# A change to a kernel

A Trainium2 kernel in raw Bass. Each change is traced through the code before it is run; then its result is given, and at the end why.

## The inputs

From the reference program:

~~~python
D_MODEL = 1024
BATCH = 1
SEQ = 256
DEPTH = 1
POOL_WIDTH = 512
POOL_WINDOWS = (2, 4, 8, 16)
POOL_GROUPS = len(POOL_WINDOWS)
POOL_GROUP_WIDTH = POOL_WIDTH // POOL_GROUPS
N_HEADS = 8
HEAD_DIM = 64
ATTN_WIDTH = N_HEADS * HEAD_DIM
N_IDX_HEADS = 4
IDX_DIM = 64
IDX_SCALE = (IDX_DIM ** -0.5) * (N_IDX_HEADS ** -0.5)
ATTN_SCALE = HEAD_DIM ** -0.5
TOPK_MAX = 256
Q_BLOCK = 128
REL_BUCKETS = 32
REL_MAX_DIST = 128
N_BRANCHES = 2
N_EXPERTS = 32
TOP_K_EXPERTS = 4
D_FF = D_MODEL
SWIGLU_LIMIT = 7.0
SWIGLU_ALPHA = 1.702
RMS_EPS = 1e-5
NEG_BIG = -1e30
SPLIT_SIZES = (POOL_WIDTH, ATTN_WIDTH, ATTN_WIDTH, ATTN_WIDTH,
               N_IDX_HEADS * IDX_DIM, IDX_DIM, N_IDX_HEADS, N_BRANCHES * D_MODEL)
D_IN = sum(SPLIT_SIZES)
kernel_name = "hybrid_pool_dsa_gated_moe_block"
_drawn_inputs = setup_inputs
def setup_inputs(seed: int = 0) -> dict:
    key = jax.random.key(seed)
    ks = jax.random.split(key, 20)
    f32 = jnp.float32
    nrm = lambda k, shape, sc: jax.random.normal(k, shape, f32) * sc
    return {
        "x": nrm(ks[0], (BATCH, SEQ, D_MODEL), 1.0),
        "mix_norm": 1.0 + nrm(ks[1], (DEPTH, D_MODEL), 0.02),
        "w_in": nrm(ks[2], (DEPTH, D_MODEL, D_IN), D_MODEL ** -0.5),
        "pool_w": nrm(ks[3], (DEPTH, POOL_GROUPS, POOL_GROUP_WIDTH, POOL_GROUP_WIDTH), POOL_GROUP_WIDTH ** -0.5),
        "pool_scale": 1.0 + nrm(ks[4], (DEPTH, POOL_WIDTH), 0.1),
        "w_branch_pool": nrm(ks[5], (DEPTH, POOL_WIDTH, D_MODEL), POOL_WIDTH ** -0.5),
        "w_branch_attn": nrm(ks[6], (DEPTH, ATTN_WIDTH, D_MODEL), ATTN_WIDTH ** -0.5),
        "rel_bias": nrm(ks[7], (REL_BUCKETS, N_HEADS), 0.5),
        "w_out": nrm(ks[8], (DEPTH, D_MODEL, D_MODEL), D_MODEL ** -0.5),
        "ffn_norm": 1.0 + nrm(ks[9], (DEPTH, D_MODEL), 0.02),
        "w_router": nrm(ks[10], (DEPTH, D_MODEL, N_EXPERTS), D_MODEL ** -0.5),
        "b_router": nrm(ks[11], (DEPTH, N_EXPERTS), 0.01),
        "w1": nrm(ks[12], (DEPTH, N_EXPERTS, D_MODEL, 2 * D_FF), D_MODEL ** -0.5),
        "b1": nrm(ks[13], (DEPTH, N_EXPERTS, 2 * D_FF), 0.01),
        "w2": nrm(ks[14], (DEPTH, N_EXPERTS, D_FF, D_MODEL), D_FF ** -0.5),
        "b2": nrm(ks[15], (DEPTH, N_EXPERTS, D_MODEL), 0.01),
        "final_norm": 1.0 + nrm(ks[16], (D_MODEL,), 0.02),
    }
def setup_inputs(seed=0):
    import zlib
    import numpy as np
    out = dict(_drawn_inputs(seed))
    spreads = {}
    factors = {'b1': 8.0, 'b2': 8.0, 'final_norm': 2.854}
    for name, (base, spread) in spreads.items():
        noise = np.random.default_rng([zlib.crc32(name.encode()), seed]).standard_normal(out[name].shape)
        drawn = base * np.exp(spread * noise) if base else spread * noise
        out[name] = __import__('jax').numpy.asarray(drawn.astype(out[name].dtype))
    for name, factor in factors.items():
        out[name] = (out[name] * factor).astype(out[name].dtype)
    return out
~~~

## The kernel

This version passes the check below. Parts that the changes do not touch are left out, as marked.

~~~python
import concourse.bass as bass
from concourse import mybir
from contextlib import ExitStack
import math
import numpy as np
P = 128
SEQ, D = 256, 1024
TB = SEQ // P
KD = D // P
HALF = 512
POOL_WINDOWS = (2, 4, 8, 16)
NH, DH = 8, 64
NIH, DI = 4, 64
TOPK = SEQ // 4
BUCKETS, MAX_DIST = 32, 128
NE, TOPE = 32, 4
F = D
LIMIT, ALPHA, EPS = 7.0, 1.702, 1e-5
NEG_BIG = -1e30
MASKED, TAKEN = -3.0e38, -3.3e38
SLOTS = 64
# ... lines 22 to 26 left out
SLOT = 2048
FRING = 3
PIECE = SLOT // 2
# ... lines 30 to 33 left out
STEPS = 12
CHUNK = 2 * SLOT
CHUNKS = 6
PLACES = 10
GROUP = 4
GROUPS = NE // GROUP
PAIRS = NE // 2
QUADS = 4
TURNS = GROUP * STEPS // 4 // QUADS
FIRST = 2
K_ID, K_TRI, K_ONE, K_IOTA, K_FOLD, K_BAND = 0, 128, 256, 384, 448, 488
N_CONST = K_BAND + 12 * 128
R_MASK, R_COMB, R_COUNT = 5, 9, 11
def hybrid_block(nc, x, x_cols, w_idx, w_front, pool_w, pool_scale, rel_bias,
# ... lines 48 to 53 left out
    with ctx:
# ... lines 55 to 60 left out
        def at(name, off, n, dt=f32, parts=P):
            assert off + n <= floats, (name, off + n, floats)
            return nc.alloc_sbuf_tensor_at(name, [parts, n], dt, offset=base + 4 * off)[:, :]
# ... lines 64 to 69 left out
        ident, tri = cst[:, K_ID:K_ID + P], cst[:, K_TRI:K_TRI + P]
# ... lines 71 to 74 left out
        ysh = nc.alloc_sbuf_tensor_at("ysh", [P, D], f32r, offset=base + 4 * o_gffn)[:, :].rearrange("p (c n) -> p c n", c=2)
# ... lines 76 to 108 left out
        bg = at("bg", o1 + 2048, HALF, f32r)
        b2s = r1[0:2 * NE, 2560:3072]
        xgT = [r1[:, o:o + 1024].rearrange("p (k s) -> p k s", k=KD) for o in (3072, 4352)]
        gTh = at("gTh", o1 + 4096, SEQ, f32r)
        gTl = at("gTl", o1 + 7296, SEQ, f32r)
        gclip = r1[:, 5376:5888]
        act = r1[:, 5888:6400]
        actT = gclip
        assert o_xs - o_wr >= HALF
        ysl = [at("ysl0", o1 + 6400, HALF, f32r), at("ysl1", o_wr, HALF, f32r)]
# ... lines 119 to 121 left out
        iota_r = r1[:, 7232:7296]
        o_masks = top[0]
# ... lines 124 to 137 left out
        rep8 = rt[:, 176:192].rearrange("p (b e) -> p b e", b=2)
        emask = rt[:, 192:256].rearrange("p (b e) -> p b e", b=2)
        eexp = rt[:, 256:320].rearrange("p (b e) -> p b e", b=2)
        comb = rt[:, 320:386].rearrange("p (b e) -> p b e", b=2)
        posn = rt[:, 386:454].rearrange("p (b e) -> p b e", b=2)
        cmax = rt[0:1, 454:455]
        uclip = rt[:, 464:976]
        b1s = rt[:, 464:1488].rearrange("p (i n) -> p i n", i=2)
        pick = rt[:, 976:1232].rearrange("p (b s) -> p b s", b=TB)
        gpick = rt[:, 1232:1488].rearrange("p (b s) -> p b s", b=TB)
# ... lines 148 to 153 stand in the diff
        o_ring = top[0]
        ring = new("ring", FRING * SLOT).rearrange("p (r n) -> p r n", r=FRING)
        o_early = top[0]
        top[0] += 2 * CHUNK
        o_gates = top[0]
        gates = new("gates", TB * 2 * D).rearrange("p (i b c) -> p i b c", i=2, b=TB)
        skew = at("skew", o_gates, SEQ)[0:NH, :]
        xcm = at("xcm", o_gates + KD * SEQ - KD, KD + KD * SEQ)
        mcol, xc = xcm[:, 0:KD], xcm[:, KD:].rearrange("p (k t) -> p k t", k=KD)
        o_split = top[0]
# ... lines 164 to 171 left out
        bu = new("bu", HALF, f32r)
        bank = [ctx.enter_context(nc.psum_tensor(f"bank{i}", [P, HALF], f32)) for i in range(8)]
        GA, UA, GATHER, YT = bank[0:4]
# ... lines 175 to 178 left out
        chunk_loaded = [sem(f"chunk_loaded{i}") for i in range(PLACES)]
        quad_loaded = [sem(f"quad_loaded{i}") for i in range(QUADS)]
        chunks_used = sem("chunks_used")
# ... lines 182 to 212 left out
        counts_done = sem("counts_done")
        combT_done, combT_ready = sem("combT_done"), sem("combT_ready")
        count_ready = sem("count_ready")
        sel_ready = sem("sel_ready")
        pick_ready, gather_done, xgT_ready = sem("pick_ready"), sem("gather_done"), sem("xgT_ready")
        gpick_ready, gT_done, gT_ready = sem("gpick_ready"), sem("gT_done"), sem("gT_ready")
        gclip_ready, sig_ready, act_ready = sem("gclip_ready"), sem("sig_ready"), sem("act_ready")
        uclip_ready, gu_ready = sem("uclip_ready"), sem("gu_ready")
        actT_done, actT_ready = sem("actT_done"), sem("actT_ready")
        y_high, y_low, scattered = sem("y_high"), sem("y_low"), sem("scattered")
# ... lines 223 to 228 stand in the diff
        out_saved = sem("out_saved")
        END = FIRST * GROUP * CHUNKS
        first = [o_early, o_early + CHUNK, o_masks, o_gates, o_bias, o_bias + CHUNK, o_split, o_split + CHUNK, o_hT, o_xs]
        assert len(first) == PLACES and o_masks + SLOT == o3 and o_xs + SLOT == o1 and o_early == o_bias + 2 * CHUNK
        place = [at(f"place{i}", off, CHUNK) for i, off in enumerate(first)]
        quad = [at(f"quad{i}", o_bias + 2 * i * CHUNK, 2 * CHUNK) for i in range(QUADS)]
        order = [c % PLACES for c in range(END - 2 * QUADS)] + [0, 1, 4, 5, 3, 6, 7, 8]
        plan = []
        for c, i in enumerate(order):
            uses = [n for n in range(c) if order[n] == i]
            plan.append((i, len(uses) + 1, uses[-1] if uses else None))
        halves = plan[END - 2 * QUADS:]
        slots = [(first[halves[2 * n][0]] - o_bias) // (2 * CHUNK) for n in range(QUADS)]
        assert sorted(slots) == list(range(QUADS))
        for n, (i, _, _) in enumerate(halves):
# ... lines 244 to 252 left out
        def _(sp):
            def load(use, src, n):
                if use >= FRING:
                    sp.wait_ge(low_ready, 2 * (use - FRING) + 2)
                sp.dma_start(ring[:, use % FRING, 0:n], src).then_inc(ring_loaded[use % FRING], 16)
            def chunk(e, j, slot, loaded):
                sp.dma_start(slot, w12[e, j // 2, :, (j % 2) * CHUNK:(j % 2 + 1) * CHUNK]).then_inc(loaded, 16)
            for i in range(2):
                part = slice(i * (KD + 4 * SEQ), KD + 4 * (i + 1) * SEQ)
                sp.dma_start(xcm[:, part], x_cols[:, part]).then_inc(xc_loaded[i], 16)
                load(i, w_idx[i, :, :], 4 * N_IDX)
            sp.dma_start(cst, consts[:, 0:K_BAND]).then_inc(cst_loaded, 16)
            sp.dma_start(hot, bucket_hot).then_inc(table_loaded, 16)
            sp.dma_start(table, rel_bias).then_inc(table_loaded, 16)
            for b in range(TB):
                sp.dma_start(xs[:, b, :], x[b * P:(b + 1) * P, :]).then_inc(x_loaded[b], 16)
            for use in range(2, N_PIECES // 2):
                if use == 24:
                    sp.wait_ge(hmax_ready, 2 * NH)
                    sp.wait_ge(piece_used, P_BA)
# ... lines 273 to 286 left out
            for c in range(3, END):
                if c < PLACES:
                    for signal, n in former_use[c - 3]:
                        sp.wait_ge(signal, n)
                else:
                    sp.wait_ge(chunks_used, 2 * plan[c][2] + 2)
                chunk(c // CHUNKS, c % CHUNKS, place[plan[c][0]], chunk_loaded[plan[c][0]])
            def load_group(r, g):
                for c in range(TURNS * QUADS):
                    i = slots[c % QUADS]
                    sp.wait_ge(chunks_used, (r * NE + g * GROUP) * STEPS + 4 * (c - QUADS + 1))
# ... lines 298 to 315 stand in the diff
                with sp.Fori(1, ROUNDS) as r:
                    with sp.Fori(0, GROUPS) as g:
                        load_group(r, g)
            for b, c, ready, n in ((0, 1, out_ready, 1), (1, 1, h_ready, TB + 1),
                                   (1, 0, out_ready, 2), (0, 0, h_ready, TB + 2)):
                half = slice(c * HALF, (c + 1) * HALF)
                sp.wait_ge(ready, n)
                sp.dma_start(out[b * P:(b + 1) * P, half], hs[:, b, half]).then_inc(out_saved, 16)
            sp.wait_ge(out_saved, 16 * 4)
        @block.gpsimd
        def _(pool):
# ... lines 327 to 350 left out
            for n, q in enumerate(ORDER):
# ... lines 352 to 354 left out
                nc.gpsimd.tensor_tensor(m, m, gates[:, 1, q // 2, half], ALU.add).then_inc(merged, 1)
# ... lines 356 to 358 left out
            pool.wait_ge(chunks_used, gain_free)
            pool.dma_start(gfin, final_norm.partition_broadcast(P)).then_inc(gfin_loaded, 16)
        @block.scalar
        def _(a):
            def squares(i, order):
                for n, q in enumerate(order):
# ... lines 365 to 370 left out
                    else:
                        a.wait_ge(scattered, 4 * PAIRS - 3 + n)
# ... lines 373 to 376 left out
            def root(i, b):
                a.wait_ge(var_ready, 2 * i + b + 1)
                nc.scalar.activation(std[:, b:b + 1], var[:, b:b + 1], ACT.Sqrt, scale=1.0 / D).then_inc(std_ready, 1)
            def fetch_root_table():
                nc.scalar.activation(warm[:, 0:1], warm[:, 1:2], ACT.Sqrt)
            def high(n):
# ... lines 383 to 386 left out
                nc.scalar.activation(piece_cols(wh[n % LOOK], n), ring_piece(n), ACT.Copy).then_inc(high_ready, 1)
# ... lines 388 to 393 left out
            def merged_high(banks):
                for j in banks:
                    a.wait_ge(tp_done, j + 1)
                    nc.scalar.activation(hTh[:, 2 * j:2 * j + 2, :],
                                         bank[j][:, :].rearrange("p (k t) -> p k t", k=2), ACT.Copy).then_inc(tp_high, 1)
# ... lines 399 to 403 left out
            def indexer_relu():
                for b in range(TB):
# ... lines 406 to 412 left out
                    for r in range(2):
                        src = bank[4 + 2 * b + r][:, :].rearrange("p (j s) -> p j s", j=2)[:, :, 0:n]
                        nc.scalar.activation(relu[:, r, :, 0:n], src, ACT.Relu,
                                             scale=float(DI ** -0.5 * NIH ** -0.5)).then_inc(relu_ready, 1)
            def group_out(g):
                a.wait_ge(piece_used, P_Q + 4 * (g + 1))
                for b in range(2):
                    src = bank[2 * (g % 2) + b][:, :]
                    pair = src.rearrange("p (b t) -> p b t", b=2)
# ... lines 422 to 427 left out
                    else:
                        if g == 4:
                            a.wait_ge(row_saved, 16)
                        nc.scalar.activation(gates[:, (g - 4) // 2, b, HALF * (g % 2):HALF * (g % 2 + 1)], src, ACT.Copy,
                                             scale=rstd[:, b:b + 1]).then_inc(half_evac, 1)
# ... lines 433 to 438 left out
            def mixed_high():
                a.wait_ge(poolw_loaded, 32)
                for g in range(4):
                    a.wait_ge(pool_done, 2 + g // 2 + 1)
                    nc.scalar.activation(mixh[:, g, :], bank[4 + g // 2][:, (g % 2) * SEQ:(g % 2 + 1) * SEQ], ACT.Copy,
                                         scale=pscale[:, g:g + 1]).then_inc(mix_high, 1)
# ... lines 445 to 453 left out
            def probs_transposed(h):
# ... lines 455 to 457 left out
                nc.scalar.activation(pT[:, h % 2, :], bank[4][:, 0:384], ACT.Copy).then_inc(pT_ready, 1)
            def attended_high(pr):
                a.wait_ge(pv_done, 2 * pr + 2)
                nc.scalar.activation(atth[:, pr, :], bank[5][:, 0:SEQ], ACT.Copy).then_inc(att_high, 1)
# ... lines 462 to 498 left out
            nc.scalar.activation(bg, b1s[:, 0, :], ACT.Copy).then_inc(b1_high, 1)
            nc.scalar.activation(bu, b1s[:, 1, :], ACT.Copy).then_inc(b1_high, 1)
            fetch_root_table()
            squares(1, ORDER)
            for j in (2, 3):
                a.wait_ge(tp_done, 4 + j + 1)
                nc.scalar.activation(xT[:, 2 * j:2 * j + 2, :],
                                     bank[j][:, :].rearrange("p (k t) -> p k t", k=2), ACT.Copy).then_inc(tp_evac, 1)
            for b in range(TB):
                root(1, b)
            a.wait_ge(parts_done, 1)
            nc.scalar.activation(parts, bank[2][:, 0:SEQ], ACT.Copy).then_inc(parts_ready, 1)
            a.wait_ge(nlmax_ready, 1)
            for b in range(TB):
                nc.scalar.activation(eexp[:, b, :], lg[:, b, 0:NE], ACT.Exp, bias=nlmax[:, b:b + 1])\
                    .then_inc(eexp_ready, 1)
            def copy_xgT(halves, h, buffer):
# ... lines 516 to 544 stand in the diff
                nc.scalar.activation(combT[half, :], bank[3][0:NE, 0:SEQ], ACT.Copy).then_inc(combT_ready, 1)
# ... lines 546 to 555 stand in the diff
                    for h in range(2):
                        copy_xgT(r * (2 * PAIRS + 2) + h + 1, h, 0)
                    with a.Fori(0, GROUPS) as g:
                        expert_group(r, g)
                a.wait_ge(scattered, ROUNDS * 4 * PAIRS)
            fetch_root_table()
            squares(2, (0, 2, 1, 3))
            for b in range(TB):
                root(2, b)
            for b, c, n in ((0, 1, 3), (1, 0, 2)):
# ... lines 566 to 568 left out
                nc.scalar.activation(hs[:, b, half], hs[:, b, half], ACT.Copy, scale=rstd[:, b:b + 1])                    .then_inc(out_ready, 1)
        @block.vector
        def _(v):
            def square_sum(i, b, squares_needed):
                v.wait_ge(squares_ready, 4 * i + squares_needed)
                nc.vector.tensor_scalar(var[:, b:b + 1], sq[:, 2 * b:2 * b + 1], sq[:, 2 * b + 1:2 * b + 2], D * EPS,
                                        ALU.add, ALU.add).then_inc(var_ready, 1)
# ... lines 576 to 590 left out
            def keys_indexed():
                v.wait_ge(piece_used, P_Q)
                v.wait_ge(rbc_ready, 1)
                for half in (slice(0, DI), slice(DI, 2 * DI)):
                    nc.vector.tensor_tensor(kiT[half, :], bank[5][0:DI, 0:SEQ], rbc[half, :], ALU.mult).then_inc(kiT_ready, 1)
            def keys_out():
                v.wait_ge(piece_used, P_V)
                for b in range(2):
                    nc.vector.tensor_tensor(kT[:, 2 * b:2 * b + 2, :], bank[2 + b][:, :].rearrange("p (b t) -> p b t", b=2),
                                            rbc.unsqueeze(1).to_broadcast([P, 2, SEQ]), ALU.mult).then_inc(k_evac, 1)
            def merged_low(banks):
                for j in banks:
                    v.wait_ge(tp_high, 4 + j + 1)
                    k = slice(2 * j, 2 * j + 2)
                    nc.vector.tensor_tensor(hTl[:, k, :], bank[j][:, :].rearrange("p (k t) -> p k t", k=2),
                                            hTh[:, k, :].bitcast(f32), ALU.subtract).then_inc(tp_low, 1)
            steps = [0]
            def taking(ins):
                ins.then_inc(taken_ready, 1)
                steps[0] += 1
                v.wait_ge(taken_ready, steps[0])
# ... lines 612 to 626 left out
            def take_quarter(b, last):
# ... lines 628 to 632 left out
                if last:
                    nc.vector.tensor_scalar(keepm[:, b, 0:n], score[:, b, 0:n], (MASKED + TAKEN) / 2, NEG_BIG,
                                            ALU.is_ge, ALU.mult).then_inc(kept_ready, 1)
# ... lines 636 to 740 left out
            nc.vector.tensor_copy(iota_r, iota1).then_inc(iota_ready, 1)
            def make_sel(e):
                for half in (slice(0, SLOTS), slice(SLOTS, 2 * SLOTS)):
                    ins = nc.vector.tensor_copy(sel[half, half], fold[half, bass.ds(e, 1)].to_broadcast([SLOTS, SLOTS]))
                ins.then_inc(sel_ready, 1)
            v.wait_ge(router_loaded, 48)
            nc.vector.tensor_tensor(wr, wr, gcol.unsqueeze(2).to_broadcast([P, KD, NE]), ALU.mult).then_inc(wr_ready, 1)
# ... lines 748 to 755 left out
            for n, q in enumerate(ORDER):
# ... lines 757 to 761 left out
                nc.vector.tensor_tensor(xh, bank[4 + q][:, :], xh, ALU.add).then_inc(x_ready, 1)
# ... lines 763 to 769 left out
            for b in range(TB):
                inverse(1, b)
                nc.vector.scalar_tensor_tensor(out=hs[:, b, :], in0=xs[:, b, :], scalar=rstd[:, b:b + 1],
                                               in1=gffn, op0=ALU.mult, op1=ALU.mult).then_inc(h_ready, 1)
# ... lines 774 to 787 left out
            nc.vector.tensor_scalar(nlmax, top8[:, :, 0], -1.0, None, ALU.mult).then_inc(nlmax_ready, 1)
# ... lines 789 to 800 left out
            link(ins)
            assert routed[0] == R_COMB
            v.wait_ge(rank_done, 1)
            link(nc.vector.scalar_tensor_tensor(out=posn[:, :, 0:NE],
                                                in0=bank[2][:, 0:2 * NE].rearrange("p (b e) -> p b e", b=2),
                                                scalar=1.0, in1=emask, op0=ALU.add, op1=ALU.mult))
            def make_picks(e):
                for b in range(TB):
                    for i in range(2):
# ... lines 810 to 852 stand in the diff
            assert routed[0] == R_COUNT
# ... lines 854 to 860 stand in the diff
                with v.Fori(1, ROUNDS) as r:
                    v.wait_ge(scattered, r * (4 * PAIRS))
                    v.wait_ge(gather_done, r * (2 * PAIRS + 2))
                    nc.vector.tensor_scalar(iota_r, iota_r, float(SLOTS), None, ALU.add).then_inc(iota_ready, 1)
                    v.wait_ge(iota_ready, r + 1)
                    make_picks(0)
                    with v.Fori(0, GROUPS) as g:
                        expert_group(r, g)
                v.wait_ge(scattered, ROUNDS * 4 * PAIRS)
            v.wait_ge(gfin_loaded, 16)
            def scaled(n, q):
                b, half = q // 2, slice(q % 2 * HALF, (q % 2 + 1) * HALF)
                v.wait_ge(squares_ready, 4 * 2 + n + 1)
                nc.vector.tensor_tensor(hs[:, b, half], YSUM[q][:, :], gfin[:, half], ALU.mult).then_inc(scaled_ready, 1)
# ... lines 875 to 881 left out
            nc.vector.scalar_tensor_tensor(out=hs[:, 1, HALF:D], in0=YSUM[3][:, :], scalar=rstd[:, 1:2],
                                           in1=gfin[:, HALF:D], op0=ALU.mult, op1=ALU.mult).then_inc(h_ready, 1)
            v.wait_ge(scaled_ready, 1)
            nc.vector.tensor_scalar(hs[:, 0, 0:HALF], hs[:, 0, 0:HALF], rstd[:, 0:1], None, ALU.mult).then_inc(h_ready, 1)
        @block.tensor
        def _(pe):
            mm = nc.tensor.matmul
# ... lines 889 to 974 left out
            def pooling():
# ... lines 976 to 978 left out
                for g in range(4):
                    ug, bk, c = slice(g * P, (g + 1) * P), bank[4 + g // 2], (g % 2) * SEQ
# ... lines 981 to 1027 left out
            for n in range(N_PIECES):
# ... lines 1029 to 1060 left out
                if n == 1:
                    pe.wait_ge(table_loaded, 32)
                    mm(bank[6][0:NH, 0:SEQ], table, hot, start=True, stop=True).then_inc(skew_done, 1)
# ... lines 1064 to 1073 left out
            lo, hi = slice(0, SLOTS), slice(SLOTS, 2 * SLOTS)
            def bias1(bk, t):
                mm(bk[:, :], sel, t, start=True, stop=False)
# ... lines 1077 to 1089 left out
            pe.wait_ge(sel_ready, 1)
# ... lines 1091 to 1101 left out
            mm(bank[2][:, NE:2 * NE], tri, emask[:, 1, :], start=False, stop=True).then_inc(rank_done, 1)
# ... lines 1103 to 1106 left out
            def gather(h):
                for k in range(4):
                    d = slice((4 * h + k) * P, (4 * h + k + 1) * P)
                    for b in range(TB):
                        ins = mm(GATHER[:, k * P:(k + 1) * P], hs[:, b, d], pick[:, b, :],
                                 start=b == 0, stop=b == TB - 1)
                ins.then_inc(gather_done, 1)
            def loaded_step(r, g, i, j):
                if isinstance(g, int):
                    if g < FIRST:
                        n, loads, _ = plan[(g * GROUP + i) * CHUNKS + j // 2]
                    else:
                        c = i * CHUNKS + j // 2
                        n, loads, _ = halves[c % (2 * QUADS)]
                        loads += 1 + c // (2 * QUADS)
                    if j % 2 == 0:
                        pe.wait_ge(chunk_loaded[n], 16 * loads)
                    return place[n][:, (j % 2) * SLOT:(j % 2 + 1) * SLOT]
                c = (i * STEPS + j) // 4
                if j % 4 == 0:
                    former = FIRST if isinstance(r, int) else FIRST + 1
                    pe.wait_ge(quad_loaded[slots[c % QUADS]], (r * GROUPS + g) * (16 * TURNS) + 16 * (c // QUADS + 1 - former * TURNS))
                return quad[slots[c % QUADS]][:, (j % 4) * SLOT:(j % 4 + 1) * SLOT]
            def scatter(experts):
                pe.wait_ge(y_low, 2 * experts)
                for b in range(TB):
                    t = slice(b * P, (b + 1) * P)
                    for c in range(2):
                        three(YSUM[2 * b + c][:, :], gTh[:, t], gTl[:, t], ysh[:, c, :], ysl[c],
                              False, True).then_inc(scattered, 1)
            def scatter_even(experts):
                pe.wait_ge(y_low, 2 * experts)
                for b in range(TB):
# ... lines 1140 to 1184 stand in the diff
                for k in range(KD):
                    if i % 2 == 0 and k % 4 == 0:
                        if opening and i == 0 and k == 4:
                            gather(1)
                        pe.wait_ge(xgT_ready, r * (2 * PAIRS + 2) + 2 * pair + k // 4 + 1)
                    w = loaded_step(r, g, i, k)
                    for bk, c in ((GA, 0), (UA, F)):
                        for part, c1 in ((lo, c), (hi, c + HALF)):
                            ins = mm(bk[part, :], xgT[i // 2 % 2][:, k, own], w[:, c1:c1 + HALF],
                                     start=False, stop=k == KD - 1)
                    ins.then_inc(chunks_used, 1)
                if opening:
                    if i == 0:
                        pe.wait_ge(combT_ready, 2)
                        pe.wait_ge(b2_loaded, 16)
                    rows = slice((i % 2) * NE, (i % 2 + 1) * NE)
                    mm(YSUM[i][:, :], combT[rows, (i // 2) * P:(i // 2 + 1) * P], b2s[rows, :],
                       start=False, stop=True, skip_group_check=True)
                if late and i % 2 == 0 and not (opening and i == 0):
                    scatter(u)
                if i % 2 == 0:
                    pe.wait_ge(gpick_ready, r * PAIRS + pair + 1)
# ... lines 1207 to 1216 stand in the diff
                gather(i % 2)
                pe.wait_ge(act_ready, u + 1)
                for c in range(4):
                    ins = nc.tensor.transpose(GA[:, c * P:(c + 1) * P], act[:, c * P:(c + 1) * P], ident)
                ins.then_inc(actT_done, 1)
                pe.wait_ge(sel_ready, u + 2)
                bias1(UA, bu)
                if i % 2 == 0:
# ... lines 1225 to 1232 stand in the diff
                    for kk in range(2):
                        k = 2 * (j - KD) + kk
                        a_k = actT[:, (k % 4) * P + (k // 4) * SLOTS:(k % 4) * P + (k // 4 + 1) * SLOTS]
                        for part, c1 in ((lo, 0), (hi, HALF)):
                            ins = mm(YT[part, :], a_k, w[:, kk, c1:c1 + HALF], start=k == 0, stop=k == KD - 1)
                    ins.then_inc(chunks_used, 1)
                bias1(GA, bg)
                if i % 2 and not late:
                    scatter(u + 1)
            pe.wait_ge(pick_ready, 1)
            gather(0)
            pe.wait_ge(routing, R_COUNT)
            for b in range(TB):
                ins = nc.tensor.transpose(bank[3][0:NE, b * P:(b + 1) * P], comb[:, b, 0:NE], ident)
            ins.then_inc(combT_done, 1)
            for e in range(FIRST * GROUP):
                expert(0, e // GROUP, e % GROUP)
# ... lines 1250 to 1261 stand in the diff
                bias1(UA, bu)
                bias1(GA, bg)
                with pe.Fori(1, ROUNDS) as r:
                    pe.wait_ge(pick_ready, r * (PAIRS + 1) + 1)
                    for h in range(2):
                        pe.wait_ge(xgT_ready, r * (2 * PAIRS + 2) + h)
                        gather(h)
                    with pe.Fori(0, GROUPS) as g:
                        for i in range(GROUP):
                            expert(r, g, i)
def constants():
# ... lines 1273 to 1280 left out
    for g, w in enumerate(POOL_WINDOWS):
# ... lines 1282 to 1285 left out
        for i, m in enumerate(blocks):
            at = K_BAND + (3 * g + i) * P
# ... lines 1288 to 1327 left out
~~~

## The check

Each version is built for the chip and then run in the instruction-level simulator with its race detector on. The run must end, and the outputs must be finite and agree with the reference within bounds. A version can fail by a data race, a semaphore race, a deadlock, NaN or inf, wrong values, a read of memory that it has not written, or a refusal by the build. The simulator fills memory that was never written with NaN and refuses most reads of bytes that still belong to an earlier tile.

## Change 1, to the kernel above

~~~diff
--- before.py
+++ after.py
@@ -148,6 +148,7 @@
         count = at("count", o3 + 2048 + 456, 1, i32, 1)
         gT2 = at("gT2", o_masks + D, SEQ)
         yl = [at(f"yl{c}", o_masks + D + SEQ + c * HALF, HALF) for c in range(2)]
+        actT_even = at("actT_even", o_masks + D + SEQ + 2 * HALF, HALF)
         junk = at("junk", o_xs, TB * D).rearrange("p (b d) -> p b d", b=TB)
         o_bias = top[0]
         bias = new("bias", NH * SEQ).rearrange("p (h s) -> p h s", h=NH)
@@ -223,6 +224,7 @@
         gT_low = sem("gT_low")
         b1_high, b1_split = sem("b1_high"), sem("b1_split")
         tail_loaded = [sem(f"tail_loaded{i}") for i in range(2)]
+        last_used = (NE - 2) * STEPS
         gT2_done, gT2_ready, out_ready = sem("gT2_done"), sem("gT2_ready"), sem("out_ready")
         scaled_ready = sem("scaled_ready")
         iota_ready = sem("iota_ready")
@@ -298,18 +300,20 @@
                     sp.dma_start(quad[i], w12[g * GROUP + c // 3, c % 3, :, :]).then_inc(quad_loaded[i], 16)
             with sp.Fori(FIRST, GROUPS - 1) as g:
                 load_group(0, g)
-            for c in range(GROUP * CHUNKS):
-                e, j, i = NE - GROUP + c // CHUNKS, c % CHUNKS, halves[c % (2 * QUADS)][0]
+            last_order = [(NE - 4, range(CHUNKS)), (NE - 3, range(CHUNKS)), (NE - 2, range(4)), (NE - 1, range(4)),
+                          (NE - 2, range(4, CHUNKS)), (NE - 1, range(4, CHUNKS))]
+            for c, (e, j) in enumerate((e, j) for e, js in last_order for j in js):
+                i = halves[c % (2 * QUADS)][0]
                 former = 2 * (c - 2 * QUADS + 1) if c >= 2 * QUADS else 4 * (c // 2 - QUADS + 1)
                 sp.wait_ge(chunks_used, (NE - GROUP) * STEPS + former)
-                if e < NE - 1 or j < CHUNKS - 3:
+                if (e, j) == (NE - 1, CHUNKS - 2):
+                    sp.dma_start(place[i], w2_last[0, :, :]).then_inc(chunk_loaded[i], 16)
+                elif (e, j) == (NE - 1, CHUNKS - 1):
+                    for lo_col, hi_col, loaded in ((0, SLOT, chunk_loaded[i]), (SLOT, SLOT + PIECE, tail_loaded[0]),
+                                                   (SLOT + PIECE, CHUNK, tail_loaded[1])):
+                        sp.dma_start(place[i][:, lo_col:hi_col], w2_last[1, :, lo_col:hi_col]).then_inc(loaded, 16)
+                else:
                     chunk(e, j, place[i], chunk_loaded[i])
-                elif j == CHUNKS - 2:
-                    sp.dma_start(place[i], w2_last[0, :, :]).then_inc(chunk_loaded[i], 16)
-                else:
-                    src, loaded = (w12[e, j // 2, :, CHUNK:], tail_loaded[0]) if j == CHUNKS - 3 else (w2_last[1, :, :], tail_loaded[1])
-                    sp.dma_start(place[i][:, 0:SLOT], src[:, 0:SLOT]).then_inc(chunk_loaded[i], 16)
-                    sp.dma_start(place[i][:, SLOT:CHUNK], src[:, SLOT:CHUNK]).then_inc(loaded, 16)
             sp.wait_ge(count_ready, 1)
             most = sp.value_load(count[0:1, 0:1], min_val=0, max_val=SEQ)
             with sp.If(most > SLOTS):
@@ -516,29 +520,40 @@
                 a.wait_ge(gather_done, halves)
                 nc.scalar.activation(xgT[buffer][:, 4 * h:4 * h + 4, :],
                                      GATHER[:, :].rearrange("p (k s) -> p k s", k=4), ACT.Copy).then_inc(xgT_ready, 1)
-            def expert_group(r, g, final=False):
-                for i in range(GROUP):
+            def sigmoid(u):
+                a.wait_ge(gclip_ready, u + 1)
+                nc.scalar.activation(act, gclip, ACT.Sigmoid, scale=ALPHA).then_inc(sig_ready, 1)
+            def gates_transposed(pair):
+                a.wait_ge(gT_done, pair + 1)
+                nc.scalar.activation(gTh, YT[:, 0:SEQ], ACT.Copy).then_inc(gT_ready, 1)
+            def act_transposed(u, t, bk):
+                a.wait_ge(actT_done, u + 1)
+                nc.scalar.activation(t, bk[:, :], ACT.Copy).then_inc(actT_ready, 1)
+            def sums_high(steps, own):
+                a.wait_ge(chunks_used, steps)
+                for c in range(2):
+                    nc.scalar.activation(ysh[own, c, :], YT[c * SLOTS:(c + 1) * SLOTS, :], ACT.Copy)\
+                        .then_inc(y_high, 1)
+            def expert_group(r, g, experts=GROUP):
+                for i in range(experts):
                     u = r * NE + g * GROUP + i
-                    a.wait_ge(gclip_ready, u + 1)
-                    nc.scalar.activation(act, gclip, ACT.Sigmoid, scale=ALPHA).then_inc(sig_ready, 1)
-                    if final and i == GROUP - 2:
-                        a.wait_ge(gT2_done, 1)
-                        nc.scalar.activation(gT2[0:SLOTS, :], YT[0:SLOTS, SEQ:2 * SEQ], ACT.Copy).then_inc(gT2_ready, 1)
-                        nc.scalar.activation(gT2[SLOTS:P, :], YT[SLOTS:P, 0:SEQ], ACT.Copy).then_inc(gT2_ready, 1)
+                    sigmoid(u)
                     if i % 2 == 0:
-                        a.wait_ge(gT_done, r * PAIRS + g * (GROUP // 2) + i // 2 + 1)
-                        nc.scalar.activation(gTh, YT[:, 0:SEQ], ACT.Copy).then_inc(gT_ready, 1)
-                    if not (final and i == GROUP - 1):
-                        copy_xgT(r * (2 * PAIRS + 2) + g * GROUP + i + 3, i % 2, (i // 2 + 1) % 2)
-                    a.wait_ge(actT_done, u + 1)
-                    nc.scalar.activation(actT, GA[:, :], ACT.Copy).then_inc(actT_ready, 1)
-                    if final and i == GROUP - 1:
-                        break
-                    a.wait_ge(chunks_used, u * STEPS + STEPS)
-                    own = slice((i % 2) * SLOTS, (i % 2 + 1) * SLOTS)
-                    for c in range(2):
-                        nc.scalar.activation(ysh[own, c, :], YT[c * SLOTS:(c + 1) * SLOTS, :], ACT.Copy)\
-                            .then_inc(y_high, 1)
+                        gates_transposed(r * PAIRS + g * (GROUP // 2) + i // 2)
+                    copy_xgT(r * (2 * PAIRS + 2) + g * GROUP + i + 3, i % 2, (i // 2 + 1) % 2)
+                    act_transposed(u, actT, GA)
+                    sums_high(u * STEPS + STEPS, slice((i % 2) * SLOTS, (i % 2 + 1) * SLOTS))
+            def last_pair():
+                u = NE - 2
+                sigmoid(u)
+                gates_transposed(PAIRS - 1)
+                a.wait_ge(gT2_done, 1)
+                nc.scalar.activation(gT2[0:SLOTS, :], YT[0:SLOTS, SEQ:2 * SEQ], ACT.Copy).then_inc(gT2_ready, 1)
+                nc.scalar.activation(gT2[SLOTS:P, :], YT[SLOTS:P, 0:SEQ], ACT.Copy).then_inc(gT2_ready, 1)
+                act_transposed(u, actT_even, GATHER)
+                sigmoid(u + 1)
+                sums_high(last_used + KD + STEPS, slice(0, SLOTS))
+                act_transposed(u + 1, actT, GA)
             copy_xgT(1, 0, 0)
             a.wait_ge(combT_done, 1)
             for half in (slice(0, NE), slice(NE, 2 * NE)):
@@ -546,10 +561,12 @@
             copy_xgT(2, 1, 0)
             with a.Fori(0, GROUPS - 1) as g:
                 expert_group(0, g)
-            expert_group(0, GROUPS - 1, final=True)
+            expert_group(0, GROUPS - 1, GROUP - 2)
+            last_pair()
             a.wait_ge(count_ready, 1)
             most = a.value_load(count[0:1, 0:1], min_val=0, max_val=SEQ)
             with a.If(most > SLOTS):
+                copy_xgT(2 * PAIRS + 1, 0, 0)
                 copy_xgT(2 * PAIRS + 2, 1, 0)
                 nc.scalar.activation(junk[:, 0, 0:1], warm[:, 1:2], ACT.Copy).then_inc(y_high, 2)
                 with a.Fori(1, ROUNDS) as r:
@@ -810,43 +827,55 @@
                         ins = nc.vector.tensor_scalar(pick[:, b, i * SLOTS:(i + 1) * SLOTS], iota_r,
                                                       posn[:, b, bass.ds(e + i, 1)], None, ALU.is_equal)
                 ins.then_inc(pick_ready, 1)
-            def expert_group(r, g, final=False):
-                for i in range(GROUP):
+            def gate_picks(r, e):
+                v.wait_ge(gather_done, r * (2 * PAIRS + 2) + e + 2)
+                for b in range(TB):
+                    for j in range(2):
+                        ins = nc.vector.tensor_scalar(gpick[:, b, j * SLOTS:(j + 1) * SLOTS], iota_r,
+                                                      posn[:, b, bass.ds(e + j, 1)],
+                                                      comb[:, b, bass.ds(e + j, 1)],
+                                                      ALU.is_equal, ALU.mult)
+                ins.then_inc(gpick_ready, 1)
+                make_picks(e + 2)
+            def activated(u, steps, e):
+                v.wait_ge(chunks_used, steps)
+                nc.vector.tensor_scalar(gclip, GA[:, :], LIMIT, None, ALU.min).then_inc(gclip_ready, 1)
+                nc.vector.tensor_scalar(uclip, UA[:, :], LIMIT, -LIMIT, ALU.min, ALU.max).then_inc(uclip_ready, 1)
+                v.wait_ge(uclip_ready, u + 1)
+                nc.vector.scalar_tensor_tensor(out=uclip, in0=uclip, scalar=1.0, in1=gclip,
+                                               op0=ALU.add, op1=ALU.mult).then_inc(gu_ready, 1)
+                v.wait_ge(sig_ready, u + 1)
+                v.wait_ge(gu_ready, u + 1)
+                nc.vector.tensor_tensor(act, uclip, act, ALU.mult).then_inc(act_ready, 1)
+                make_sel(e + 1)
+            def gates_low(pair):
+                v.wait_ge(gT_ready, pair + 1)
+                nc.vector.tensor_tensor(gTl, YT[:, 0:SEQ], gTh.bitcast(f32), ALU.subtract).then_inc(gT_low, 1)
+            def sums_low(u, own):
+                for c in range(2):
+                    v.wait_ge(y_high, 2 * u + c + 1)
+                    nc.vector.tensor_tensor(ysl[c][own, :], YT[c * SLOTS:(c + 1) * SLOTS, :],
+                                            ysh[own, c, :].bitcast(f32), ALU.subtract).then_inc(y_low, 1)
+            def expert_group(r, g, experts=GROUP):
+                for i in range(experts):
                     e = g * GROUP + i
                     u = r * NE + e
                     if i % 2 == 0:
-                        v.wait_ge(gather_done, r * (2 * PAIRS + 2) + e + 2)
-                        for b in range(TB):
-                            for j in range(2):
-                                ins = nc.vector.tensor_scalar(gpick[:, b, j * SLOTS:(j + 1) * SLOTS], iota_r,
-                                                              posn[:, b, bass.ds(e + j, 1)],
-                                                              comb[:, b, bass.ds(e + j, 1)],
-                                                              ALU.is_equal, ALU.mult)
-                        ins.then_inc(gpick_ready, 1)
-                        make_picks(e + 2)
-                    v.wait_ge(chunks_used, u * STEPS + KD)
-                    nc.vector.tensor_scalar(gclip, GA[:, :], LIMIT, None, ALU.min).then_inc(gclip_ready, 1)
-                    nc.vector.tensor_scalar(uclip, UA[:, :], LIMIT, -LIMIT, ALU.min, ALU.max).then_inc(uclip_ready, 1)
-                    v.wait_ge(uclip_ready, u + 1)
-                    nc.vector.scalar_tensor_tensor(out=uclip, in0=uclip, scalar=1.0, in1=gclip,
-                                                   op0=ALU.add, op1=ALU.mult).then_inc(gu_ready, 1)
-                    v.wait_ge(sig_ready, u + 1)
-                    v.wait_ge(gu_ready, u + 1)
-                    nc.vector.tensor_tensor(act, uclip, act, ALU.mult).then_inc(act_ready, 1)
-                    make_sel(e + 1)
+                        gate_picks(r, e)
+                    activated(u, u * STEPS + KD, e)
                     if i % 2 == 0:
-                        v.wait_ge(gT_ready, r * PAIRS + g * (GROUP // 2) + i // 2 + 1)
-                        nc.vector.tensor_tensor(gTl, YT[:, 0:SEQ], gTh.bitcast(f32), ALU.subtract).then_inc(gT_low, 1)
-                    if final and i == GROUP - 1:
-                        for c, bk in enumerate((UA, YT)):
-                            v.wait_ge(chunks_used, u * STEPS + KD + 2 * (c + 1))
-                            nc.vector.tensor_copy(yl[c], bk[:, :]).then_inc(y_low, 1)
-                        break
-                    own = slice((i % 2) * SLOTS, (i % 2 + 1) * SLOTS)
-                    for c in range(2):
-                        v.wait_ge(y_high, 2 * u + c + 1)
-                        nc.vector.tensor_tensor(ysl[c][own, :], YT[c * SLOTS:(c + 1) * SLOTS, :],
-                                                ysh[own, c, :].bitcast(f32), ALU.subtract).then_inc(y_low, 1)
+                        gates_low(r * PAIRS + g * (GROUP // 2) + i // 2)
+                    sums_low(u, slice((i % 2) * SLOTS, (i % 2 + 1) * SLOTS))
+            def last_pair():
+                u = NE - 2
+                gate_picks(0, u)
+                activated(u, last_used + KD, u)
+                gates_low(PAIRS - 1)
+                activated(u + 1, last_used + 2 * KD, u + 1)
+                sums_low(u, slice(0, SLOTS))
+                for c, bk in enumerate((UA, GATHER)):
+                    v.wait_ge(chunks_used, last_used + KD + STEPS + 2 * (c + 1))
+                    nc.vector.tensor_copy(yl[c], bk[:, :]).then_inc(y_low, 1)
             make_picks(0)
             v.wait_ge(counts_done, 1)
             link(nc.vector.tensor_reduce(cmax, bank[3][0:1, 0:NE], X, ALU.max))
@@ -854,7 +883,8 @@
             nc.vector.tensor_copy(count, cmax).then_inc(count_ready, 1)
             with v.Fori(0, GROUPS - 1) as g:
                 expert_group(0, g)
-            expert_group(0, GROUPS - 1, final=True)
+            expert_group(0, GROUPS - 1, GROUP - 2)
+            last_pair()
             v.wait_ge(count_ready, 1)
             most = v.value_load(count[0:1, 0:1], min_val=0, max_val=SEQ)
             with v.If(most > SLOTS):
@@ -1140,45 +1170,80 @@
                     t = slice(b * P, (b + 1) * P)
                     for c in range(2):
                         three(YSUM[2 * b + c][:, :], gTh[lo, t], gTl[lo, t], ysh[lo, c, :], ysl[c][lo, :], False, True)
-            def last_expert():
-                u = NE - 1
-                for k in range(KD):
-                    w = loaded_step(0, GROUPS - 1, GROUP - 1, k)
-                    if k == KD - 1:
-                        pe.wait_ge(tail_loaded[0], 16)
-                    for bk, c in ((GA, 0), (UA, F)):
-                        for part, c1 in ((lo, c), (hi, c + HALF)):
-                            ins = mm(bk[part, :], xgT[(GROUP - 1) // 2 % 2][:, k, hi], w[:, c1:c1 + HALF],
-                                     start=False, stop=k == KD - 1)
-                    ins.then_inc(chunks_used, 1)
-                scatter_even(u)
+            def last_chunk(c):
+                n, loads, _ = halves[c % (2 * QUADS)]
+                pe.wait_ge(chunk_loaded[n], 16 * (loads + 1 + c // (2 * QUADS)))
+                return place[n]
+            def transposed_act(bk):
+                for c in range(4):
+                    ins = nc.tensor.transpose(bk[:, c * P:(c + 1) * P], act[:, c * P:(c + 1) * P], ident)
+                ins.then_inc(actT_done, 1)
+            def columns_of(t, k):
+                return t[:, (k % 4) * P + (k // 4) * SLOTS:(k % 4) * P + (k // 4 + 1) * SLOTS]
+            def last_pair():
+                u, c0 = NE - 2, (GROUP - 2) * CHUNKS
+                def first_matrix(own, c0):
+                    for k in range(KD):
+                        if k % 2 == 0:
+                            t = last_chunk(c0 + k // 2)
+                        w = t[:, (k % 2) * SLOT:(k % 2 + 1) * SLOT]
+                        for bk, c in ((GA, 0), (UA, F)):
+                            for part, c1 in ((lo, c), (hi, c + HALF)):
+                                ins = mm(bk[part, :], xgT[1][:, k, own], w[:, c1:c1 + HALF], start=False, stop=k == KD - 1)
+                        ins.then_inc(chunks_used, 1)
+                pe.wait_ge(xgT_ready, 2 * PAIRS)
+                first_matrix(lo, c0)
+                scatter(u)
+                pe.wait_ge(gpick_ready, PAIRS)
+                for b in range(TB):
+                    ins = nc.tensor.transpose(YT[:, b * P:(b + 1) * P], gpick[:, b, :], ident)
+                ins.then_inc(gT_done, 1)
+                for b in range(TB):
+                    ins = nc.tensor.transpose(YT[lo, SEQ + b * P:SEQ + (b + 1) * P], gpick[:, b, hi], ident)
+                ins.then_inc(gT2_done, 1)
+                pe.wait_ge(uclip_ready, u + 1)
                 pe.wait_ge(act_ready, u + 1)
-                for c in range(4):
-                    ins = nc.tensor.transpose(GA[:, c * P:(c + 1) * P], act[:, c * P:(c + 1) * P], ident)
-                ins.then_inc(actT_done, 1)
+                transposed_act(GATHER)
+                pe.wait_ge(sel_ready, u + 2)
+                bias1(UA, bu)
+                bias1(GA, bg)
+                first_matrix(hi, c0 + 4)
+                pe.wait_ge(gT_low, PAIRS)
+                pe.wait_ge(gT2_ready, 2)
                 pe.wait_ge(actT_ready, u + 1)
-                for c, bk in enumerate((UA, YT)):
-                    for k in range(0, KD, 2):
-                        if k % 4 == 0:
-                            w = loaded_step(0, GROUPS - 1, GROUP - 1, KD + 2 * c + k // 4).rearrange("p (k n) -> p k n", k=4)
-                        if c and k == KD // 2:
-                            pe.wait_ge(tail_loaded[1], 16)
-                        for part, kk in ((lo, k), (hi, k + 1)):
-                            a_k = actT[:, (kk % 4) * P + (kk // 4) * SLOTS:(kk % 4) * P + (kk // 4 + 1) * SLOTS]
-                            ins = mm(bk[part, :], a_k, w[:, kk % 4, :], start=k == 0, stop=k == KD - 2)
-                        if k % 4:
+                for c in range(2):
+                    w = last_chunk(c0 + 8 + c).rearrange("p (k n) -> p k n", k=4)
+                    for kk in range(4):
+                        k = 4 * c + kk
+                        for part, c1 in ((lo, 0), (hi, HALF)):
+                            ins = mm(YT[part, :], columns_of(actT_even, k), w[:, kk, c1:c1 + HALF], start=k == 0, stop=k == KD - 1)
+                        if kk % 2:
                             ins.then_inc(chunks_used, 1)
-                pe.wait_ge(gT2_ready, 2)
-                for c in range(2):
-                    pe.wait_ge(y_low, 2 * u + c + 1)
+                pe.wait_ge(act_ready, u + 2)
+                transposed_act(GA)
+                scatter_even(u + 1)
+                pe.wait_ge(actT_ready, u + 2)
+                def scatter_last(c):
+                    pe.wait_ge(y_low, 2 * (u + 1) + c + 1)
                     for b in range(TB):
                         mm(YSUM[2 * b + c][:, :], gT2[:, b * P:(b + 1) * P], yl[c], start=False, stop=True,
                            skip_group_check=True).then_inc(scattered, 1)
+                for c, bk in enumerate((UA, GATHER)):
+                    w = last_chunk(c0 + 10 + c).rearrange("p (k n) -> p k n", k=KD)
+                    for k in range(0, KD, 2):
+                        if c and k == KD // 2:
+                            scatter_last(0)
+                        if c and k >= KD // 2:
+                            pe.wait_ge(tail_loaded[(k - KD // 2) // 2], 16)
+                        for part, kk in ((lo, k), (hi, k + 1)):
+                            ins = mm(bk[part, :], columns_of(actT, kk), w[:, kk, :], start=k == 0, stop=k == KD - 2)
+                        if k % 4:
+                            ins.then_inc(chunks_used, 1)
+                scatter_last(1)
             def expert(r, g, i):
                 e = g * GROUP + i
                 u = r * NE + e
                 opening = isinstance(g, int) and g == 0
-                final = isinstance(g, int) and g == GROUPS - 1
                 late = isinstance(r, int)
                 pair = g * (GROUP // 2) + i // 2
                 own = slice((i % 2) * SLOTS, (i % 2 + 1) * SLOTS)
@@ -1207,10 +1272,6 @@
                     for b in range(TB):
                         ins = nc.tensor.transpose(YT[:, b * P:(b + 1) * P], gpick[:, b, :], ident)
                     ins.then_inc(gT_done, 1)
-                    if final and i == GROUP - 2:
-                        for b in range(TB):
-                            ins = nc.tensor.transpose(YT[lo, SEQ + b * P:SEQ + (b + 1) * P], gpick[:, b, hi], ident)
-                        ins.then_inc(gT2_done, 1)
                     pe.wait_ge(pick_ready, r * (PAIRS + 1) + pair + 2)
                 else:
                     pe.wait_ge(xgT_ready, r * (2 * PAIRS + 2) + 2 * pair + 3)
@@ -1225,8 +1286,6 @@
                     pe.wait_ge(gT_low, r * PAIRS + pair + 1)
                 else:
                     pe.wait_ge(y_low, 2 * u)
-                if final and i == GROUP - 2:
-                    pe.wait_ge(gT2_ready, 2)
                 pe.wait_ge(actT_ready, u + 1)
                 for j in range(KD, STEPS):
                     w = loaded_step(r, g, i, j).rearrange("p (k n) -> p k n", k=2)
@@ -1250,12 +1309,14 @@
             with pe.Fori(FIRST, GROUPS - 1) as g:
                 for i in range(GROUP):
                     expert(0, g, i)
-            for i in range(GROUP - 1):
+            for i in range(GROUP - 2):
                 expert(0, GROUPS - 1, i)
-            last_expert()
+            last_pair()
             pe.wait_ge(count_ready, 1)
             most = pe.value_load(count[0:1, 0:1], min_val=0, max_val=SEQ)
             with pe.If(most > SLOTS):
+                pe.wait_ge(pick_ready, PAIRS + 1)
+                gather(0)
                 pe.wait_ge(xgT_ready, 2 * PAIRS + 1)
                 gather(1)
                 pe.wait_ge(sel_ready, NE + 1)
~~~

### Trace

1. The hunks, in order.
   - Buffers: adds `actT_even` at `o_masks + D + SEQ + 2 * HALF`, width HALF.
   - Constant `last_used = (NE - 2) * STEPS` = 360.
   - sp: the last group's chunk order becomes 6, 6, 4, 4, 2, 2; the tail splits into three DMAs.
   - scalar: helpers and `last_pair`; an added `copy_xgT(2 * PAIRS + 1, 0, 0)` under the If.
   - vector: helpers and `last_pair`; `yl` is read from UA and GATHER.
   - tensor: `last_pair` replaces experts 30 and 31; an added `gather(0)` under the If.

2. Space for `actT_even`. Offsets from `o_masks`: gT2 1024..1280, yl 1280..2304, actT_even 2304..2816. The assert `o_masks + SLOT == o3` puts o3 at `o_masks`+2048, so actT_even covers o3+256..o3+768. `count` sits at `o3 + 2048 + 456`, so if `rt` begins at o3+2048 it is clear. Place 2 is `o_masks` with CHUNK 4096, covering o3-2048..o3+2048. It is in `order` only for the first END-8 = 40 chunks, and the last eight use 0, 1, 4, 5, 3, 6, 7, 8. Its last use is c=32, expert 5, long consumed. yl already covers o3..o3+256 in the passing code. actT_even stays inside place 2's former range.

3. Dtype: actT is `gclip`, a slice of r1, and `gTh` there is declared f32r separately at overlapping offsets. Does a matmul mix f32 actT_even with an f32r `w`? `place` is `at(...)`, f32 by default, and the old code multiplied xgT from r1 by place. `act` is transposed with `ident`, and `gclip.. = r1[...]` and `gT2`, `yl` are f32 too. `b2s = r1[...]` and `bitcast(f32)` appears only on f32r tiles, so r1 is f32. The types match.

4. SP order. c counts 0..23: e28 0-5, e29 6-11, e30 j0-3 at 12-15, e31 j0-3 at 16-19, e30 j4,5 at 20,21, e31 j4,5 at 22,23. The PE reads c0 = 2*6 = 12: `first_matrix(lo, 12)`, `first_matrix(hi, 16)`, `last_chunk(20 + c)`, `last_chunk(22 + c)`. These match. The chunks_used waits: for c>=8, 336 + 2*(c-7); chunk c-8 is used after 2*(c-7) steps. Consumption follows the same order, two increments per chunk. For e30's second matrix the increment comes at kk 1 and 3, two per chunk. The final c=23 waits for 336+32, chunk 15's use. Fine.

5. chunk_loaded counts: `loads + 1 + c // 8` for c=22, 23. The c=23 first part increments chunk_loaded by 16 and the halves tail_loaded 16 each. The PE waits chunk_loaded on `last_chunk(23)`, then tail 0 at k=4, tail 1 at k=6. With k of width HALF 512: k 0-3 in 0..2048 = SLOT, k 4,5 in SLOT..SLOT+PIECE (1024), k 6,7 the rest. Correct. In c=22 (a full place), w is `[p, 8, 512]`, k 0-7. `w2_last[0]` gives 4096 columns, one output half. The old code put w2_last[0] in one place and w2_last[1] in the other with the same k-major layout across two SLOTs of four. Consistent.

6. chunks_used totals. Start of the pair: 360. After the first matrix: 368. After the second first matrix: 376 = last_used+2*KD. e30's second matrix: +4 = 380 = last_used+KD+STEPS (360+8+12). e31: UA after 4 pairs with increments at k=2 and 6, +2 = 382, GATHER 384. Vector waits 380+2 and 380+4. Match. NE*STEPS = 384, so the later rounds keep their base.

7. GA/UA overwriting. After `first_matrix(lo)`, Vector reads GA, UA for clips. PE waits `uclip_ready` u+1 and act_ready u+1 (act follows sigmoid). uclip follows gclip on the same Vector queue, and act_ready is a later Vector op, so GA and UA are read. Then bias1 starts GA, UA; `sel_ready` u+2 = 32. make_sel(e+1) increments: initial 1, then after expert e, e+2. Was `sel` still read by previous bias1? make_sel(31) runs after act(30), and the bias for expert 30 preceded first_matrix. For make_sel(32) after act(31), bias1 for 31 precedes chunks_used 376. OK. `fold` at e=32 was read by the old code too.

8. GATHER use. Was the last gather consumed before `transposed_act(GATHER)`? In `expert(28)` and `(29)` the PE calls `gather(i % 2)` for pair 15: halves g*GROUP+i+3 = 31, 32. PE waits xgT_ready 2*PAIRS = 32 before first_matrix, so all copies landed. Scalar copies actT_even from GATHER at actT_done 31; UA/GATHER e31 output starts after actT_ready u+2, and scalar's act_transposed(u) precedes. Also actT_ready u+1 was waited. gather_done: old ran the gather for i=30 too (33); now total 32. Vector's gate_picks(0, 30) waits `e + 2` = 32. Good. Its make_picks(32) follows, pick_ready 17 = PAIRS+1. `pick` was read by the gathers, both done at 32.

9. Under the If: pe waits pick_ready 17, gather(0), giving gather_done 33; scalar `copy_xgT(33,0,0)` gives xgT_ready 33; pe waits 33, gather(1) gives 34; scalar 34. Round 1's base is 34. Does `gather(0)` overwrite GATHER while Vector reads it for yl[1]? scatter_last(1) waits y_low 2*31+2 = 64, which follows. xgT[0] was last read by experts 28, 29. Fine.

10. y_low and y_high. sums_high gives y_high 62; sums_low(30) y_low 62; yl y_low 63, 64. scatter_even(31) waits 2*31 = 62, scatter_last 63, 64. Scalar adds y_high 2 under the If. Consistent. `scatter(u)` for experts 28, 29 waits y_low 60 and gTh from pair 14; afterwards gates_transposed overwrites gTh after gT_done, issued after scatter(u). PE completes in order per the Trainium skill (TensorE). `scattered` totals: the pair 14 scatter adds 4, scatter_last 4; the even one none. squares(2) waits 4*PAIRS-3+n = 61+n. Previously same order: c=0 banks first. Fine.

11. YT timing. gate transposes into YT after scatter(u) with y_low 60, so YT sums were read. gT2 writes YT rows lo, cols 256..511; Scalar reads `YT[SLOTS:P, 0:SEQ]` and `YT[0:SLOTS, SEQ:]`. Vector gates_low reads YT 0:256 while Scalar reads YT for gT2: is that a bank conflict? gates_low waits gT_ready 16, and Scalar next reads YT for gT2.

   The Vector read follows only gT_ready, so the two may overlap. The same overlap exists in the removed code only in a different order: there gT2 was copied before gTh, so gT_ready implied gT2 done.

12. In the old scalar order: `if final and i == GROUP - 2: a.wait_ge(gT2_done, 1)`, two gT2 copies, then `gT_done`, gTh, `gT_ready`. ScalarE is strict FIFO, so Vector's YT read began after all three Scalar reads. Now `gates_transposed(PAIRS - 1)` posts gT_ready first, and the gT2 copies follow. Also PE's gT2 transposes write YT after gT_done: Scalar's gTh read waits only gT_done, incremented on the second transpose, while the PE then writes `YT[lo, SEQ...]` in the same bank.

   Could something hold the PE back? The gT2 transposes follow directly with no wait, so the PE writes YT while Scalar reads YT[:, 0:SEQ]: the same bank, quadrants 0 and 1. In the old code Scalar waited gT2_done before any YT read. That wait is gone from before the gTh copy.

13. Does another wait close it? gpick_ready precedes both transposes; Scalar's gate is `sigmoid(u)`, which waits gclip_ready 31, set after chunks_used 368. The PE meanwhile does scatter(u) — twelve matmuls or so — before the transposes, so sigmoid has usually finished and Scalar sits waiting at gT_done. The gTh copy then starts as the gT2 transposes run. The Trainium skill's PSUM page says a TensorE write and a ScalarE read in one bank × quadrant collide even at disjoint columns. Columns 0:256 against 256:512 do not overlap in bytes, but the bank does. Vector against Scalar on YT is a second such pair.

14. Weighing: counts, slots and chunk order hold. The fault is the lost ordering on YT's bank, on two pairs of engines. A bank conflict between engines counts as a race, and the missing order shows on any schedule that a detector examines. The forecast is a data race on YT around the gT2 transposes.

Verdict before the run: it fails with a data race (chance of passing: 10 in 100).

### Result

The version failed with a data race.

~~~text
PsumBankConflict: PSUM bank conflict (core 0): Activation READ(bank3) and the earlier PE WRITE(bank3) both use PSUM bank 3, partitions 0-31, and nothing orders them: the earlier instruction is PE instruction #3010 and engine Activation is only synchronized with PE instructions through #3008.
Prior Instruction I-4762 :  PE Matmult out=[dt.float32@bank3_set+384:[[512, 64], [1, 128]]] in=[dt.float32@cst_50_set:[[488, 128], [1, 128]], dt.float32@r3_73_set+3472:[[3584, 128], [1, 64]]] start_tensor_calc=True stop_tensor_calc=True is_transpose=True tile_size=(128, 64) tile_position=(0, 0)  update:S[gT2_done]++1
Current Instruction I-1059 : ACT Activation wait:S[gT_done]>=16 out=[dt.float32r@gTh_65_set:[[256, 128], [1, 256]]] in=[dt.float32@bank3_set:[[512, 128], [1, 256]], 0, 1, 0] func=ActivationFunctionType.Copy  update:S[gT_ready]++1
~~~

## Trying a fix

Step 12 found it: Activation's bank3 read waits for gT_done 16, so it knows PE through #3008, while gT2_done's transpose is #3010. Restoring the order gT2_done, both gT2 copies, then gTh also ends step 11's Scalar and Vector overlap on YT, which an early wait alone would leave.

~~~diff
--- before.py
+++ after.py
@@ -547,8 +547,8 @@
                 u = NE - 2
                 sigmoid(u)
-                gates_transposed(PAIRS - 1)
                 a.wait_ge(gT2_done, 1)
                 nc.scalar.activation(gT2[0:SLOTS, :], YT[0:SLOTS, SEQ:2 * SEQ], ACT.Copy).then_inc(gT2_ready, 1)
                 nc.scalar.activation(gT2[SLOTS:P, :], YT[SLOTS:P, 0:SEQ], ACT.Copy).then_inc(gT2_ready, 1)
+                gates_transposed(PAIRS - 1)
                 act_transposed(u, actT_even, GATHER)
                 sigmoid(u + 1)
~~~

All three Scalar reads of YT now follow the last PE transpose, and gT_ready is posted after them, so `gates_low` cannot overlap a gT2 copy. No count changes. The PE waits for gT2_ready and gT_low only after `first_matrix(hi, c0 + 4)`, and neither transpose waits for Scalar, so no cycle forms. The remaining risk is a second fault in the rearranged pair, for example the buffer under `actT_even`; the printed counts and bank orders agree. Chance of passing: 87 in 100.

The patched version passed the check.

In the simulator the run confirms that the reordered Scalar reads leave no reported conflict; the patched version was not run on a chip. This cures the fault and keeps the new pair schedule; the gTh copy can no longer start before the gT2 transposes end, and it now follows both gT2 copies in Scalar's queue. "All three Scalar reads of YT" omits `sums_high`, which reads YT later. "Neither transpose waits for Scalar" holds only of the work in Scalar's `last_pair`: before the transposes the PE waits for `xgT_ready` and, through `y_low`, for `y_high`, but Scalar posts those counts before `last_pair`, so no cycle forms. Alternatively, in this last pair, raise `gT_done` on the last gT2 transpose in place of `gT2_done`, drop Scalar's wait for `gT2_done`, and make Vector wait for `gT2_ready` before `gates_low(PAIRS - 1)`; that was not tested.

## Why change 1 failed

The deciding rule is the Trainium skill's PSUM page's: two engines' unordered accesses to one bank and quadrant conflict, whatever the columns. Before the change, Scalar's wait for the later signal protected the lines: PE matmuls complete in program order, so it covered all four transposes. A chip could be harmed: that page measures a TensorE write against a ScalarE read raising `PSUM_COLLISION`, with mostly wrong data read.

The trace in hindsight. Step 12 decided it. Step 11 is false in "The same overlap exists in the removed code": there Scalar's gT2 copies preceded `gT_ready`, so Vector's `gates_low` could not meet them. The pair that it asks about, Vector against Scalar on YT, is real by the printed order but unreported; the patched version closes it by the same move. Step 14's "two pairs of engines" leaves out a third: Vector's `gates_low` waits only for `gT_ready`, so in the failing version it was not ordered against PE's gT2 transposes into YT either; the move closes that as well. Step 13's "twelve matmuls or so" guesses at `three`, whose body is left out. Step 3's type of r1 and step 2's former contents of o3 rest on left-out lines; step 2's `rt` at o3+2048 is borne out if r3 begins at o3, since gpick's 1232+128+64 = 1424 appears at r3+3472. The passing run answers the remaining doubts in the simulator.

To carry over. When a reordering moves a PSUM access ahead of a wait, or a signal ahead of a PSUM access, check which accesses by other engines to the same bank and quadrant that wait or signal kept apart, reads and writes alike and whatever the columns.
